# A change to a kernel

A Trainium2 kernel in Tile. Each change is traced through the code before it is run; then its result is given, and at the end why.

## The inputs

From the reference program:

~~~python
D_MODEL = 1024
BATCH = 1
SEQ = 256
DEPTH = 2
CHUNK = 64
N_A = DEPTH // 2
N_B = DEPTH - N_A
RET_HEADS = 4
RET_QK_DIM = D_MODEL // RET_HEADS
RET_V_DIM = 2 * D_MODEL // RET_HEADS
ROPE_BASE = 10000.0
FOX_HEADS = 16
FOX_HEAD_DIM = D_MODEL // FOX_HEADS
Q_BLOCK = 128
FORGET_BIAS = 3.0
D_FF = 2816
N_EXPERTS = 8
TOP_K = 2
D_FF_EXPERT = 3584
N_DENSE = (DEPTH + 1) // 2
N_MOE = DEPTH // 2
EPS = 1e-6
kernel_name = "yoco_retention_fox_moe_trunk"
_drawn_inputs = setup_inputs
def setup_inputs(seed: int = 0) -> dict:
    key = jax.random.key(seed)
    ks = jax.random.split(key, 32)
    D = D_MODEL
    f32 = jnp.float32
    def nrm(k, shape):
        return jax.random.normal(k, shape, f32)
    def w(k, shape, fan_in, scale=1.0):
        return nrm(k, shape) * (scale * fan_in ** -0.5)
    return {
        "x": nrm(ks[0], (BATCH, SEQ, D)),
        "c": nrm(ks[1], (BATCH, D)),
        "ada_w": w(ks[2], (DEPTH, D, 6 * D), D, 0.5),
        "ada_b": 0.02 * nrm(ks[3], (DEPTH, 6 * D)),
        "norm_g": 1.0 + 0.01 * nrm(ks[4], (DEPTH, 2, D)),
        "ret_w_in": w(ks[5], (N_A, D, 6 * D), D),
        "ret_w_o": w(ks[6], (N_A, 2 * D, D), 2 * D),
        "kv_ada_w": w(ks[7], (D, 2 * D), D, 0.5),
        "kv_ada_b": 0.02 * nrm(ks[8], (2 * D,)),
        "kv_norm_g": 1.0 + 0.01 * nrm(ks[9], (D,)),
        "fox_w_kv": w(ks[10], (D, 2 * D), D),
        "fox_w_f": w(ks[11], (D, FOX_HEADS), D),
        "fox_b_f": FORGET_BIAS + 0.1 * nrm(ks[12], (FOX_HEADS,)),
        "fox_w_qg": w(ks[13], (N_B, D, 2 * D), D),
        "fox_w_o": w(ks[14], (N_B, D, D), D),
        "ffn_w_gate": w(ks[15], (N_DENSE, D, D_FF), D),
        "ffn_w_up": w(ks[16], (N_DENSE, D, D_FF), D),
        "ffn_w_down": w(ks[17], (N_DENSE, D_FF, D), D_FF),
        "router_w": w(ks[18], (N_MOE, D, N_EXPERTS), D),
        "router_b": 0.01 * nrm(ks[19], (N_MOE, N_EXPERTS)),
        "moe_w_gate": w(ks[20], (N_MOE, N_EXPERTS, D, D_FF_EXPERT), D),
        "moe_w_up": w(ks[21], (N_MOE, N_EXPERTS, D, D_FF_EXPERT), D),
        "moe_w_down": w(ks[22], (N_MOE, N_EXPERTS, D_FF_EXPERT, D), D_FF_EXPERT),
        "final_ada_w": w(ks[23], (D, 2 * D), D, 0.5),
        "final_ada_b": 0.02 * nrm(ks[24], (2 * D,)),
        "final_norm_g": 1.0 + 0.01 * nrm(ks[25], (D,)),
    }
def setup_inputs(seed=0):
    import zlib
    import numpy as np
    out = dict(_drawn_inputs(seed))
    spreads = {}
    factors = {'norm_g': 4.051,
     'kv_ada_b': 7.619,
     'kv_norm_g': 8.0,
     'fox_w_f': 3.667,
     'fox_b_f': 8.0,
     'router_b': 4.41,
     'final_norm_g': 34.59,
     'final_ada_b': 2.995}
    for name, (base, spread) in spreads.items():
        noise = np.random.default_rng([zlib.crc32(name.encode()), seed]).standard_normal(out[name].shape)
        drawn = base * np.exp(spread * noise) if base else spread * noise
        out[name] = __import__('jax').numpy.asarray(drawn.astype(out[name].dtype))
    for name, factor in factors.items():
        out[name] = (out[name] * factor).astype(out[name].dtype)
    return out
~~~

## The kernel

This version passes the check below. Parts that the changes do not touch are left out, as marked.

~~~python
from contextlib import ExitStack
from functools import partial
import numpy as np
import concourse.bass as bass
import concourse.tile as tile
from concourse import mybir
from concourse._compat import with_exitstack
F32 = mybir.dt.float32
F32R = mybir.dt.float32r
I32 = mybir.dt.int32
AF = mybir.ActivationFunctionType
OP = mybir.AluOpType
AX = mybir.AxisListType
PSUM = bass.MemoryType.PSUM
D, S, KT, TT = 1024, 256, 8, 2
EPS = 1e-6
RH, CHUNK = 4, 64
FH = 16
DFF, NE, DFE = 2816, 8, 3584
NEG = -1e30
def constants():
    f = np.float32
# ... lines 23 to 41 left out
def trunk(ctx: ExitStack, tc: tile.TileContext, x, c, ada_w, ada_b, norm_g, ret_w_in, ret_w_o,
# ... lines 43 to 46 left out
    mm, vec, act = nc.tensor.matmul, nc.vector, nc.scalar
    def pool(name, bufs=1, **kw):
        return tc.tile_pool(name=name, bufs=bufs, reuse_waits="tile", **kw)
# ... lines 50 to 52 left out
    BANKS = {"mm": 4, "at": 4}
    def bank(shape, name="pm", tag="mm"):
        return ps.tile(shape, F32, tag=tag, bufs=BANKS[tag], name=name)
    def row_bcast(src, offset, n):
        return bass.AP(tensor=src.tensor, offset=src.offset + offset, ap=[[0, 128], [1, n]])
    def rearr(src, offset, pitch, kt, n):
        return bass.AP(tensor=src.tensor, offset=src.offset + offset,
                       ap=[[pitch, 128], [128 * pitch, kt], [1, n]])
    class Ring:
        def __init__(self, tag, dtype, n):
            self.tag, self.dtype, self.n = tag, dtype, 0
            self.base, self.more, self.phase = [(wp, n)], [], None
        def extend(self, p, n, phase):
            self.more, self.phase, self.n = [(p, n)], phase, 0
        def size(self, phase):
            return sum(k for _, k in self.slots(phase))
        def slots(self, phase):
            return (self.more if phase is not None and phase == self.phase else []) + self.base
        def tile(self, shape, phase=None):
            slots = self.slots(phase)
            i = self.n % sum(k for _, k in slots)
            self.n += 1
            for p, k in slots:
                if i < k:
                    return p.tile(shape, self.dtype, tag=self.tag, bufs=k, name=self.tag)
                i -= k
    NR, NW = 4, 6
    rawr, hir, lor = Ring("raw", F32, NR), Ring("whi", F32R, NW), Ring("wlo", F32R, NW)
    class Stream:
        def __init__(self):
            self.items, self.loaded, self.used, self.h = [], 0, 0, 0
            self.raws, self.made, self.spare = {}, [], 2
        def load(self, upto):
            while self.loaded < min(upto, len(self.items)):
                it = self.items[self.loaded]
                raw = rawr.tile(it["shape"], it.get("phase"))
                nc.sync.dma_start(raw, it["src"])
                self.raws[self.loaded] = raw
                self.loaded += 1
        def step(self, later):
# ... lines 93 to 107 left out
            hi = hir.tile(hs, it["phase"])
            act.copy(hi, part)
            lo = lor.tile(hs, it["phase"])
# ... lines 111 to 115 left out
        def done(self):
            del self.raws[self.used]
            self.used += 1
        def fill(self, spare, steps):
            later = []
            while self.used < len(self.items) and steps > 0:
                it = self.items[self.used]
                if "use" not in it and len(self.made) >= hir.size(it["phase"]) - spare:
                    break
                self.step(later)
                steps -= 1
            return later
        def half(self, steps=3):
            while not self.made:
                self.start()
            w = self.made.pop(0)
            later = self.fill(self.spare, steps)
            tick()
            for f in later:
                f()
            return w
        def start(self):
            later = []
            self.step(later)
            for f in later:
                f()
    stream = Stream()
    side, queue = [], []
    def tick():
        for g in side[::-1]:
            if next(g, "end") == "end":
                side.remove(g)
        if queue:
            g = queue.pop(0)
            if next(g, "end") != "end":
                side.append(g)
    def flush():
        while side or queue:
            tick()
    def split(hi, lo, src):
        act.copy(hi, src)
        vec.tensor_tensor(lo, src, hi.bitcast(F32), op=OP.subtract)
# ... lines 158 to 164 left out
    crow = xp.tile([8, 128], F32, name="crow")
    nc.sync.dma_start(crow, c.rearrange("b (k p) -> (b k) p", p=128))
    cm = keep.tile([128, 904], F32, name="cm")
    nc.sync.dma_start(cm[:, :256], misc[:, :256])
    ident, ones, tri, stri, iota = (cm[:, i * 128:(i + 1) * 128] for i in range(5))
    fmask, prio = cm[:, 640:896], cm[:, 896:904]
    xt = xp.tile([128, TT, D], F32, name="xt")
    nc.sync.dma_start(xt, x.rearrange("b (t p) d -> p (b t) d", p=128))
    invd = keep.tile([128, 1], F32, name="invd")
    vec.memset(invd, 1.0 / D)
    epsc = keep.tile([128, 1], F32, name="epsc")
    vec.memset(epsc, EPS)
    csil = keep.tile([128, KT], F32, name="csil")
    vcol = keep.tile([128, 152], F32, name="vcol")
    ng = lambda i: vcol[:, 112 + i * 8:120 + i * 8]
    kvg = vcol[:, 144:152]
    hT = np1.tile([128, KT, S], F32, name="hT")
    wf = keep.tile([128, KT, FH], F32, name="wf")
    bf = keep.tile([128, FH], F32, name="bf")
    rw = keep.tile([128, KT, NE], F32, name="rw")
    rb_ = keep.tile([NE, 1], F32, name="rb_")
    cols, rowp, early_rows = {}, [], []
    def ada_add(acc, raw, kt, kt0=0):
        if kt == kt0:
            vec.tensor_scalar(acc, raw[:, kt % 2, :], csil[:, kt:kt + 1], None, op0=OP.mult)
        else:
            vec.scalar_tensor_tensor(acc, raw[:, kt % 2, :], csil[:, kt:kt + 1], acc, op0=OP.mult, op1=OP.add)
    def ada_acc():
        return np1.tile([128, D], F32, tag="adaacc", bufs=4, name="adaacc")
    def ada_col(acc, key, bias):
# ... lines 195 to 199 left out
        t = keep.tile([128, 8], F32, name=f"ada_{key}")
# ... lines 201 to 204 left out
        vec.tensor_tensor(t, t, bias, op=OP.add)
        cols[key] = t
    def ada_row(acc, key, off, plus, times):
        t = keep.tile([128, D], F32, name=key)
        off_t = rowp[0].tile([128, D], F32, tag="rowb", name="rowb")
# ... lines 210 to 217 left out
        if times is not None:
            g = rowp[0].tile([128, D], F32, tag="rowb", name="rowg")
# ... lines 220 to 225 left out
    def col_sum(m, block, v, start, stop):
        if start and m % 4 == 0:
            pcs.append(bank([128, 4], name="pc", tag="at"))
        mm(pcs[m // 4][:, m % 4:m % 4 + 1], block, v, start=start and m % 4 == 0, stop=stop, skip_group_check=True)
    def first_items(name):
        src, off, pitch, _ = ada_src(0, name)
        acc = first[name] = ada_acc()
        on_pe = (0, 2) if name == "sh1" else ()
        def use(raw, kt):
            if kt in on_pe:
                for m in range(8):
                    col_sum(m, raw[:, kt % 2, m * 128:(m + 1) * 128], csil[:, kt:kt + 1], kt == on_pe[0], False)
                return
            if name == "sc1" or kt < KT - 2:
                ada_add(acc, raw, kt, 1 if 0 in on_pe else 0)
                return
            sl = slice(kt % 2 * 512, kt % 2 * 512 + 512)
            for k in range(2):
                vec.scalar_tensor_tensor(acc[:, sl], raw[:, k, sl], csil[:, KT - 2 + k:KT - 1 + k], acc[:, sl],
                                         op0=OP.mult, op1=OP.add)
        return [dict(src=rearr(src, off + s * 256 * pitch, pitch, 2, D), shape=[128, 2, D],
                     use=lambda raw, k, s=s: use(raw, 2 * s + k)) for s in range(4)]
    ADA = ("sh1", "sc1", "g1", "sh2", "sc2", "g2")
    def ada_src(l, name):
        i = ADA.index(name)
        return ada_w, l * D * 6 * D + i * D, 6 * D, vcol[:, l * 48 + i * 8:l * 48 + i * 8 + 8]
    kept = []
    def gap():
        if kept:
            g = kept.pop(0)
            next(g)
            next(g)
            queue.append(g)
            queue.extend(kept)
            kept.clear()
    def ada_items(src, offset, pitch, finish, keep_back=False, rows=False):
# ... lines 262 to 267 left out
                def late():
                    yield
                    yield
                    yield from finish(hold["acc"])
# ... lines 272 to 279 left out
    def ada_cols(l, name, keep_back=False):
        src, off, pitch, bias = ada_src(l, name)
        return ada_items(src, off, pitch, lambda acc: ada_col(acc, f"{name}_{l}", bias), keep_back)
    def kv_cols(i, key, keep_back=False):
        return ada_items(kv_ada_w, i * D, 2 * D,
                         lambda acc: ada_col(acc, key, vcol[:, 96 + i * 8:104 + i * 8]), keep_back)
    def rows(src, off, pitch, key, bias, plus, times):
        return ada_items(src, off, pitch, lambda acc: ada_row(acc, key, bias, plus, times), rows=True)
    def gain(key, g, name):
        t = keep.tile([128, KT], F32, name=name)
        vec.scalar_tensor_tensor(t, cols[key], 1.0, g, op0=OP.add, op1=OP.mult)
        return t
    K8, K4, K2 = ([128, KT, 256], "n"), ([128, 4, 512], "k"), ([128, 2, D], "n")
    def want(src, offset, pitch, kind, phase=None):
        shape, by = kind
        return [dict(src=rearr(src, offset, pitch, shape[1], shape[2]), shape=shape, by=by, phase=phase)]
    def want4(src, offset, pitch, phase=None):
        return sum((want(src, offset + hf * 512 * pitch, pitch, K4, phase) for hf in range(2)), [])
    def mixed(weights, others, lo, hi):
        res, done = [], 0
        for i, w in enumerate(weights):
            res.append(w)
            upto = min(len(others), max(0, -(-len(others) * (i + 1 - lo) // max(1, hi - lo))))
            res += others[done:upto]
            done = max(done, upto)
        return res + others[done:]
    NJ, EJ = DFF // 256, DFE // 512
# ... lines 307 to 346 left out
    def rsqrt(p, v, shape, name):
        iv = p.tile(shape, I32, name=name + "i", tag="rs_i", bufs=2)
        y = p.tile(shape, F32, name=name + "y", tag="rs_y", bufs=2)
        t = p.tile(shape, F32, name=name + "t", tag="rs_t", bufs=2)
        vec.tensor_scalar(iv, v.bitcast(I32), 1, None, op0=OP.logical_shift_right)
        vec.tensor_scalar(iv, iv, -1.0, 1597463007.0, op0=OP.mult, op1=OP.add)
        g = iv.bitcast(F32)
        for _ in range(3):
# ... lines 355 to 359 left out
    def newton(r, u, v):
        vec.reciprocal(r, v)
        vec.tensor_tensor(u, u, r, op=OP.mult)
        vec.tensor_tensor(u, u, r, op=OP.mult)
        vec.scalar_tensor_tensor(r, u, 1.5, r, op0=OP.add, op1=OP.mult)
    class Norm:
        def __init__(self, p):
            self.p, self.sq, self.n = p, [], 0
            self.st = bank([128, TT], name="st", tag="at")
            self.v = p.tile([128, TT], F32, name="nv")
        def square(self, kt):
            if kt == 0:
                act.activation(self.v[:, 0:1], epsc, AF.Sqrt)
            sq = self.p.tile([128, S], F32, tag="mt", bufs=8, name="sq")
            act.activation(sq, hT[:, kt, :], AF.Square)
            self.sq.append(sq)
        def sum(self, upto=KT):
            while self.n < min(upto, len(self.sq)):
                for t in range(TT):
                    mm(self.st[:, t:t + 1], self.sq[self.n][:, t * 128:(t + 1) * 128], invd,
                       start=(self.n == 0 and t == 0), stop=(self.n == KT - 1), skip_group_check=True)
                self.n += 1
        def finish(self, fillers=(gap, gap)):
# ... lines 383 to 387 left out
            r = p.tile([128, TT], F32, name="nr")
            u = p.tile([128, TT], F32, name="nu")
            vec.tensor_scalar(u, self.st, EPS, -0.5, op0=OP.add, op1=OP.mult)
            newton(r, u, v)
            dg = p.tile([128, TT, 128], F32, name="dg")
# ... lines 393 to 397 left out
        def modulate(self, g, sh, hi, lo=None):
            ts = []
            for kt in range(KT):
                t = self.p.tile([128, S], F32, tag="mt", bufs=8, name="mt")
# ... lines 402 to 411 left out
    def run(gen):
        for _ in gen:
            pass
    PASSES = ((0, 0), (1, 0), (0, 1))
    def proj_b(dst, xs, first=False):
        if first:
            w = [stream.half(), stream.half()]
# ... lines 419 to 430 left out
    def proj_a(dsts, w, xs, kt0, nk, first, last):
        for t, dst in enumerate(dsts):
            for k in range(nk):
                for i, (a, b) in enumerate(PASSES):
                    mm(dst, xs[b][:, kt0 + k, t * 128:t * 128 + 128], w[a][:, k, :],
                       start=(first and k == 0 and i == 0), stop=(last and k == nk - 1 and i == 2))
    def proj_a4(dsts, xs):
        for i in range(4):
            proj_a(dsts, stream.half(), xs, i * 2, 2, i == 0, i == 3)
# ... lines 440 to 455 left out
    def accs():
        return [bank([128, 2, S], name=f"acc{i}") for i in range(4)]
    vrow = xp.tile([128, 2, 128], F32, name="vrow")
# ... lines 459 to 467 left out
    for kt in range(0, KT, 2):
        px = bank([128, 2, S], name="px")
# ... lines 470 to 477 left out
    for _ in range(4):
# ... lines 479 to 484 left out
    for _ in range(5):
# ... lines 486 to 490 left out
    for _ in range(4):
# ... lines 492 to 494 left out
    with ExitStack() as st:
        rp = st.enter_context(rpool("rp"))
        ah = rp.tile([128, KT, S], F32R, name="ah")
        al = rp.tile([128, KT, S], F32R, name="al")
        sh = keep.tile([128, KT], F32, name="ada_sh1_0")
# ... lines 500 to 513 left out
        rot = rp.tile([128, 2, S], F32, name="rot")
# ... lines 515 to 517 left out
        def rotary(name, first=False):
            pq = bank([128, 2, S], name="pq")
            proj_b(pq, xs, first)
            t1 = rp.tile([128, 2, S], F32, tag="rt1", name="rt1")
            t2 = rp.tile([128, 2, S], F32, tag="rt2", name="rt2")
            q = rp.tile([128, 2, S], F32, tag=name, bufs=2, name=name)
            vec.tensor_tensor(t1, pq, rot[:, None, 0, :].to_broadcast([128, 2, S]), op=OP.mult)
            vec.tensor_tensor(t2, pq, rot[:, None, 1, :].to_broadcast([128, 2, S]), op=OP.mult)
            vec.tensor_tensor(q[:, 0, :], t1[:, 0, :], t2[:, 1, :], op=OP.subtract)
            vec.tensor_tensor(q[:, 1, :], t1[:, 1, :], t2[:, 0, :], op=OP.add)
            return q
        def token_major(name, fn):
            dst = [bank([128, 512], name="pa") for _ in range(TT)]
            proj_a4(dst, xs)
            o = rp.tile([128, TT, 512], F32, tag=name, bufs=2, name=name)
            for t in range(TT):
                act.activation(o[:, t, :], dst[t], fn)
            return o
        def mix(h, q, k, v, sg, dec):
# ... lines 537 to 541 left out
            sd = rp.tile([128, 384], F32, tag="sd", bufs=1, name="sd")
# ... lines 543 to 549 left out
            mv = rp.tile([128, TT, 2], F32, tag="mv", bufs=2, name="mv")
            for t in range(TT):
                bs = rp.tile([128, 6], F32, tag="bs", bufs=2, name="bs")
                vec.bn_stats(bs, po[t])
                vec.bn_aggr(mv[:, t, :], bs)
            var = rp.tile([128, TT], F32, tag="var", bufs=2, name="var")
# ... lines 556 to 564 left out
            zh = rp.tile([128, 4, S], F32R, tag="zh", bufs=3, name="zh")
            zl = rp.tile([128, 4, S], F32R, tag="zl", bufs=3, name="zl")
# ... lines 567 to 575 left out
        for h in range(RH):
# ... lines 577 to 582 left out
            dec = rp.tile([128, 384], F32, tag="dec", bufs=2, name="dec")
# ... lines 584 to 598 left out
    with ExitStack() as st:
        fp = st.enter_context(rpool("fp"))
        mh = fp.tile([128, KT, S], F32R, name="mh")
        ml = fp.tile([128, KT, S], F32R, name="ml")
# ... lines 603 to 606 left out
        for j in range(NJ + 1):
            if j < NJ:
                pg = bank([128, 2, S], name="pg", tag="at")
                proj_b(pg, xs, j == 0)
                hd = fp.tile([128, 2, S], F32, tag="hd", bufs=2, name="hd")
# ... lines 612 to 615 left out
                hh = fp.tile([128, 2, S], F32R, tag="hh", bufs=2, name="hh")
                hl = fp.tile([128, 2, S], F32R, tag="hl", bufs=2, name="hl")
# ... lines 618 to 626 left out
    with ExitStack() as st:
        xp2 = st.enter_context(rpool("xp2"))
        kh = xp2.tile([128, KT, S], F32R, tag="kh", name="kh")
        kl = xp2.tile([128, KT, S], F32R, tag="kl", name="kl")
        qh = xp2.tile([128, KT, S], F32R, name="qh")
        ql = xp2.tile([128, KT, S], F32R, name="ql")
# ... lines 633 to 638 left out
        Ft = xp2.tile(S3, F32, name="Ft")
        Fh = xp2.tile([FH, 384], F32R, name="Fh")
        Fl = xp2.tile([FH, 384], F32R, name="Fl")
        nsel = xp2.tile([FH, FH], F32R, name="nsel")
        wfh = xp2.tile([128, KT, FH], F32R, name="wfh")
        wfl = xp2.tile([128, KT, FH], F32R, name="wfl")
        def forget():
# ... lines 646 to 650 left out
            fT = xp2.tile([128, S], F32, tag="fz2", bufs=2, name="fT")[0:FH, :]
# ... lines 652 to 657 left out
            fz, fa, fe, fu, fl, fr = (xp2.tile(S3, F32, name=n) for n in ("fz", "fa", "fe", "fu", "fl", "fr"))
# ... lines 659 to 677 left out
            yield
            pF = bank(S3, name="pF", tag="at")
            mm(pF[:, 0, :], tri, fz[:, 0, :], start=True, stop=True)
            mm(pF[:, 1, :], ones, fz[:, 0, :], start=True, stop=False)
# ... lines 682 to 684 left out
            yield
            pFT = bank([FH, 384], name="pFT", tag="at")
            for i, t in enumerate((0, 0, 1)):
                nc.tensor.transpose(pFT[:, i * 128:(i + 1) * 128], Ft[:, t, :], ident)
            split(Fh, Fl, pFT)
            yield
        def early():
            yield from norm.modulate(Gq, cols["sh1_1"], qh, ql)
        kT = xp2.tile([128, KT, S], F32, name="fkT")
        def keys(j):
            pk = bank([128, 2, S], name="pk")
            proj_b(pk, kv, j == 0)
            act.copy(kT[:, 2 * j:2 * j + 2, :], pk)
        def queries(j):
            pk = bank([128, 2, S], name="pk")
            proj_b(pk, xs)
            q = xp2.tile([128, 2, S], F32, tag="fqT", bufs=2, name="fqT")
            act.activation(q, pk, AF.Copy, scale=0.125)
            return q
        def inverse(sg):
            yield
            for n in range(4):
                part = sg[:, n * 128:(n + 1) * 128]
                vec.tensor_scalar(part, part, 1.0, None, op0=OP.add)
                vec.reciprocal(part, part)
                yield
        def out_gates(j):
            pk = bank([128, 2, S], name="pk")
            proj_b(pk, xs)
            sg = xp2.tile([128, 2, S], F32, tag="fsg", bufs=2, name="fsg")
            act.activation(sg, pk, AF.Exp, scale=-1.0)
            sgs[j] = sg
            side.append(inverse(sg.rearrange("p k n -> p (k n)")))
        def values(n):
            dst = [bank([128, 512], name="pv2") for _ in range(TT)]
            proj_a4(dst, kv)
            for t in range(TT):
                act.copy(vv[:, t, n * 512:(n + 1) * 512], dst[t])
        sgs, os_ = {}, {}
        def head(h, q):
# ... lines 725 to 727 left out
            sel = nsel[:, h:h + 1].to_broadcast([FH, 128])
            pS = bank([128, 384], name="pS", tag="at")
            mm(pS, sel, Fh, start=True, stop=False, skip_group_check=True)
            mm(pS, sel, Fl, start=False, stop=False, skip_group_check=True)
            for t, sl in enumerate((slice(0, 128), slice(128, 384))):
                mm(pS[:, sl], q[b0:b0 + 64, i, t * 128:t * 128 + 128], kT[b0:b0 + 64, kt, 0:t * 128 + 128],
                   start=False, stop=True, skip_group_check=True)
            dm = xp2.tile([128, 384], F32, tag="dm", bufs=4, name="dm")
# ... lines 736 to 739 left out
            mx = xp2.tile([128, 2], F32, tag="mx", bufs=4, name="mx")
            vec.tensor_reduce(mx[:, 0:1], dm[:, 0:128], axis=AX.X, op=OP.max, negate=True)
            vec.tensor_reduce(mx[:, 1:2], dm[:, 128:384], axis=AX.X, op=OP.max, negate=True)
            sm = xp2.tile([128, 2], F32, tag="sm", bufs=4, name="sm")
# ... lines 744 to 749 left out
            yield
            pT = bank([128, 384], name="pT", tag="at")
            for b in range(3):
                nc.tensor.transpose(pT[:, b * 128:(b + 1) * 128], dm[:, b * 128:(b + 1) * 128], ident)
            pts = xp2.tile([128, 384], F32, tag="pts", bufs=2, name="pts")
            act.copy(pts, pT)
            yield
            if h % 2 == 0:
                os_[h // 2] = bank([128, S], name="oT", tag="at")
            oT = os_[h // 2]
            vs = slice(h * 64, h * 64 + 64)
# ... lines 761 to 763 left out
            if h % 2:
                z = xp2.tile([128, S], F32, tag="fz2", bufs=2, name="fz2")
                vec.tensor_tensor(z, oT, sgs[j][:, i, :], op=OP.mult)
                act.copy(fzh[:, h // 2, :], z)
                yield
                vec.tensor_tensor(fzl[:, h // 2, :], z, fzh[:, h // 2, :].bitcast(F32), op=OP.subtract)
            yield
        side.append(early())
        keys(0)
        split(wfh, wfl, wf)
        keys(1)
        keys(2)
        side.append(forget())
        keys(3)
        vv = xp2.tile([128, TT, D], F32, name="vv")
        values(0)
        values(1)
        fzh = xp2.tile([128, KT, S], F32R, tag="kh", name="fzh")
        fzl = xp2.tile([128, KT, S], F32R, tag="kl", name="fzl")
# ... lines 783 to 787 left out
        for j in range(4):
# ... lines 789 to 791 left out
            out_acc(acc, (fzh[:, 2 * j:2 * j + 2, :], fzl[:, 2 * j:2 * j + 2, :]), 2, j == 0, j == 3,
                    cols.get("g1_1"), norm)
    mo = ctx.enter_context(rpool("mo"))
    wp2 = ctx.enter_context(rpool("wp2"))
    rawr.extend(wp2, 5, "moe")
    mth = mo.tile([128, TT, D], F32R, name="mth")
    mtl = mo.tile([128, TT, D], F32R, name="mtl")
    htok = mo.tile([128, TT, D], F32, name="htok")
    gates = mo.tile([128, TT, NE], F32, name="gates")
    posm = mo.tile([128, TT, NE], F32, name="posm")
    flag = mo.tile([128, 1], I32, name="flag")
    stream.load(stream.used + rawr.size("moe"))
    with ExitStack() as st:
        rt = st.enter_context(rpool("rt"))
        strir, onesr = (rt.tile([128, 128], F32R, name=n) for n in ("strir", "onesr"))
        act.copy(strir, stri)
        act.copy(onesr, ones)
        phts = []
        def turn_h(t):
            for n in range(2):
                pm = bank([128, 4, 128], name="pht")
                for k in range(4):
                    nc.tensor.transpose(pm[:, k, :], hT[:, n * 4 + k, t * 128:(t + 1) * 128], ident)
                phts.append((htok[:, t, n * 512:(n + 1) * 512], pm.rearrange("p k n -> p (k n)")))
        norm.finish([partial(turn_h, 0), partial(turn_h, 1)])
        for dst, src in phts[:2]:
            act.copy(dst, src)
        m32 = rt.tile([128, KT, S], F32, name="m32")
        run(norm.modulate(gain("sc2_1", ng(3), "G11"), cols["sh2_1"], m32))
        for dst, src in phts[2:]:
            act.copy(dst, src)
        pl = bank([NE, S], name="pl", tag="at")
        for kt in range(KT):
            mm(pl, rw[:, kt, :], m32[:, kt, :], start=(kt == 0), stop=(kt == KT - 1))
        for f in stream.fill(0, 1):
            f()
        lgT = rt.tile([NE, S], F32, name="lgT")
        act.activation(lgT, pl, AF.Identity, bias=rb_)
        pms = []
        for t in range(TT):
            for n in range(2):
# ... lines 833 to 835 left out
                pm = pm.rearrange("p k n -> p (k n)")
                sl = slice(n * 512, (n + 1) * 512)
                act.copy(mth[:, t, sl], pm)
                pms.append((mtl[:, t, sl], pm, mth[:, t, sl].bitcast(F32)))
        sh3 = [128, TT, NE]
        b8 = lambda a: a[:, :, None].to_broadcast(sh3)
        lg = bank(sh3, name="lg", tag="at")
        for t in range(TT):
            nc.tensor.transpose(lg[:, t, :], lgT[:, t * 128:(t + 1) * 128], ident[0:NE, 0:NE])
        prb = prio[:, None, :].to_broadcast(sh3)
        def top(src, name):
            m = mo.tile([128, TT], F32, name=name + "m")
            vec.tensor_reduce(m, src, axis=AX.X, op=OP.max)
            eq = rt.tile(sh3, F32, name=name + "e")
            vec.tensor_tensor(eq, src, b8(m), op=OP.is_equal)
            vec.tensor_tensor(eq, eq, prb, op=OP.mult)
            pm_ = rt.tile([128, TT], F32, name=name + "p")
            vec.tensor_reduce(pm_, eq, axis=AX.X, op=OP.max)
            oh = mo.tile(sh3, F32, name=name + "o")
            vec.tensor_tensor(oh, eq, b8(pm_), op=OP.is_equal)
            return m, oh
        m1, oh1 = top(lg, "t1")
        lg2 = rt.tile(sh3, F32, name="lg2")
        vec.scalar_tensor_tensor(lg2, oh1, -3e38, lg, op0=OP.mult, op1=OP.add)
        m2, oh2 = top(lg2, "t2")
        sel = rt.tile(sh3, F32R, name="sel")
        vec.tensor_tensor(sel, oh1, oh2, op=OP.add)
        for o, pm, hi in pms[:2]:
            vec.tensor_tensor(o, pm, hi, op=OP.subtract)
        pc = bank([128, 3, NE], name="pcum", tag="at")
        mm(pc[:, 0, :], strir, sel[:, 0, :], start=True, stop=True)
        mm(pc[:, 1, :], onesr, sel[:, 0, :], start=True, stop=False)
        mm(pc[:, 1, :], strir, sel[:, 1, :], start=False, stop=True)
        mm(pc[:, 2, :], onesr, sel[:, 0, :], start=True, stop=False)
        mm(pc[:, 2, :], onesr, sel[:, 1, :], start=False, stop=True)
        vec.scalar_tensor_tensor(posm, pc[:, 0:2, :], 1.0, sel.bitcast(F32), op0=OP.add, op1=OP.mult)
        vec.tensor_scalar(posm, posm, -1.0, None, op0=OP.add)
        P0 = mo.tile([128, TT, 128], F32R, name="P0")
        for t in range(TT):
            vec.tensor_scalar(P0[:, t, :], iota, posm[:, t, 0:1], None, op0=OP.is_equal)
        for o, pm, hi in pms[2:]:
            vec.tensor_tensor(o, pm, hi, op=OP.subtract)
        for f in stream.fill(0, 4):
            f()
        cmax = rt.tile([128, 1], F32, name="cmax")
        vec.tensor_reduce(cmax, pc[:, 2, :], axis=AX.X, op=OP.max)
        vec.tensor_scalar(cmax, cmax, 128.0, None, op0=OP.is_gt)
        vec.tensor_copy(flag, cmax)
    def weigh():
        e2, g1 = (mo.tile([128, TT], F32, name=n) for n in ("e2", "g1"))
        vec.tensor_tensor(e2, m2, m1, op=OP.subtract)
        yield
        act.activation(e2, e2, AF.Exp)
        yield
        vec.tensor_scalar(g1, e2, 1.0, None, op0=OP.add)
        vec.reciprocal(g1, g1)
        vec.tensor_tensor(e2, e2, g1, op=OP.mult)
        t8 = mo.tile(sh3, F32, name="t8")
        vec.tensor_tensor(t8, oh2, b8(e2), op=OP.mult)
        vec.tensor_tensor(gates, oh1, b8(g1), op=OP.mult)
        vec.tensor_tensor(gates, gates, t8, op=OP.add)
        yield
    p1.close()
    g2row = cols["g2row"]
    with ExitStack() as st:
        ep = st.enter_context(pool("ep"))
        gh = ep.tile([128, TT, NE], F32R, name="gh")
        gl = ep.tile([128, TT, NE], F32R, name="gl")
        idr = ep.tile([128, 128], F32R, name="idr")
        act.copy(idr, ident)
        ex = {}
        def gather(e, P=None):
            if P is None:
                P = ep.tile([128, TT, 128], F32R, tag="P", bufs=1, name="P")
                for t in range(TT):
                    vec.tensor_scalar(P[:, t, :], iota, posm[:, t, e:e + 1], None, op0=OP.is_equal)
                yield
            xe = [ep.tile([128, KT, 128], F32R, tag=nm, bufs=2, name=nm) for nm in ("xeh", "xel")]
            ex[e] = d = {"x": xe}
            for i, (src, dst) in enumerate(zip((mth, mtl), xe)):
                for n in range(2):
                    px = bank([128, 4, 128], name="pxe", tag="at")
                    for k in range(4):
                        kt = n * 4 + k
                        for t in range(TT):
                            mm(px[:, k, :], src[:, t, kt * 128:(kt + 1) * 128], P[:, t, :],
                               start=(t == 0), stop=(t == 1))
                    act.copy(dst[:, n * 4:n * 4 + 4, :], px)
                    yield
            if e == 0:
                yield from weigh()
                split(gh, gl, gates)
                yield
            pPT = bank([128, S], name="pPT", tag="at")
            for t in range(TT):
                mm(pPT[:, t * 128:(t + 1) * 128], P[:, t, :], idr, start=True, stop=True)
            d["PT"] = ep.tile([128, S], F32R, tag="PT", bufs=2, name="PT")
            act.copy(d["PT"], pPT)
            yield
            pg = bank([128, 2, NE], name="pgs", tag="at")
            i = 0
            for t in range(TT):
                for g in (gh, gl):
                    mm(pg[:, 0, :], P[:, t, :], g[:, t, :], start=(i == 0), stop=(i == 3))
                    i += 1
            d["gs"] = ep.tile([128, 1], F32, tag="gs", bufs=2, name="gs")
            vec.tensor_copy(d["gs"], pg[:, 0, e:e + 1])
            yield
        def turn(e, j, hd, res):
            yield
            pT = bank([128, 4, 128], name="pTe", tag="at")
            for k in range(4):
                nc.tensor.transpose(pT[:, k, :], hd[:, k * 128:(k + 1) * 128], ident)
            hh = ep.tile([128, 4, 128], F32R, tag="ehh", bufs=2, name="ehh")
            hl = ep.tile([128, 4, 128], F32R, tag="ehl", bufs=2, name="ehl")
            split(hh, hl, pT)
            res += [hh, hl]
        yd = []
        def down(e, j, res):
            if j == 0:
                yd[:] = [bank([128, 512], name="yd", tag="at") for _ in range(2)]
            for hf in range(2):
                for n in range(2):
                    w = stream.half()
                    proj_a([yd[n]], w, res, hf * 2, 2, j == 0 and hf == 0, j == EJ - 1 and hf == 1)
            if j < EJ - 1:
                return
            yh = ep.tile([128, D], F32R, tag="yh", name="yh")
            yl = ep.tile([128, D], F32R, tag="yl", name="yl")
            ys = []
            for n in range(2):
                y = ep.tile([128, 512], F32, tag="y", bufs=2, name="y")
                vec.scalar_tensor_tensor(y, yd[n], ex[e]["gs"], g2row[:, n * 512:(n + 1) * 512],
                                         op0=OP.mult, op1=OP.mult)
                ys.append(y)
            for n, y in enumerate(ys):
                split(yh[:, n * 512:(n + 1) * 512], yl[:, n * 512:(n + 1) * 512], y)
            side.append(scatter(ex[e]["PT"], yh, yl))
        def scatter(PT, yh, yl):
            for n in range(2):
                sl = slice(n * 512, (n + 1) * 512)
                for t in range(TT):
                    yield
                    pz = bank([128, 512], name="psc", tag="at")
                    mm(pz, PT[:, t * 128:(t + 1) * 128], yh[:, sl], start=True, stop=False)
                    mm(pz, PT[:, t * 128:(t + 1) * 128], yl[:, sl], start=False, stop=True)
                    vec.tensor_tensor(htok[:, t, sl], htok[:, t, sl], pz, op=OP.add)
        g0 = gather(0, P0)
        for _ in range(4):
            next(g0)
        side.append(g0)
        todo = None
        for e in range(NE):
            for j in range(EJ):
                if j == EJ - 2 and e < NE - 1:
                    side.append(gather(e + 1))
                pgu = []
                last = e == NE - 1 and j == EJ - 1
                if last:
                    stream.spare = 5
                for _ in range(2):
                    pd = bank([128, 512], name="pgu")
                    proj_a4([pd], ex[e]["x"])
                    pgu.append(pd)
                    if len(pgu) == 1:
                        hd = ep.tile([128, 512], F32, tag="ehd", bufs=2, name="ehd")
# ... lines 1002 to 1004 left out
                if last:
                    side.append(turn(e, j, hd, res))
                if todo:
                    down(*todo)
                if not last:
                    side.append(turn(e, j, hd, res))
                todo = (e, j, res)
        flush()
# ... lines 1013 to 1016 left out
    with tc.If(rv > 0):
        overflow(tc, pool, bank, rawr, ident, iota, posm, gates, mth, mtl, htok, g2row, pick,
                 moe_w_gate, moe_w_up, moe_w_down)
    with ExitStack() as st:
        fn = st.enter_context(pool("fn"))
        ss, v, r, u = (fn.tile([128, TT], F32, name=n) for n in ("fss", "fv", "fr", "fu"))
        act.activation(v[:, 0:1], epsc, AF.Sqrt)
        os = []
        for t in range(TT):
            sq = fn.tile([128, D], F32, tag="fsq", bufs=2, name="fsq")
            act.activation(sq, htok[:, t, :], AF.Square, accum_out=ss[:, t:t + 1])
            o = fn.tile([128, D], F32, tag="fo", bufs=2, name="fo")
            vec.tensor_tensor(o, htok[:, t, :], cols["fscale"], op=OP.mult)
            os.append(o)
        act.activation(v, ss, AF.Sqrt, bias=epsc, scale=1.0 / D)
        vec.tensor_scalar(u, ss, -0.5 / D, -0.5 * EPS, op0=OP.mult, op1=OP.add)
        newton(r, u, v)
        for t, o in enumerate(os):
            for n in range(2):
                sl = slice(n * 512, (n + 1) * 512)
                vec.scalar_tensor_tensor(o[:, sl], o[:, sl], r[:, t:t + 1], cols["fshift"][:, sl],
                                         op0=OP.mult, op1=OP.add)
                nc.sync.dma_start(out[0, t * 128:(t + 1) * 128, sl], o[:, sl])
def overflow(tc, pool, bank, rawr, ident, iota, posm, gates, mth, mtl, htok, g2row, pick,
             moe_w_gate, moe_w_up, moe_w_down):
    nc = tc.nc
    mm, vec, act = nc.tensor.matmul, nc.vector, nc.scalar
    with ExitStack() as st:
        op = st.enter_context(pool("ov"))
        with tc.For_i(0, NE, 1) as e:
            pk = op.tile([128, NE], F32, name="o_pk")
            nc.sync.dma_start(pk, pick[bass.ds(e, 1), :, :].rearrange("o p e -> p (o e)"))
            pe = op.tile([128, TT], F32, name="o_pe")
            ge = op.tile([128, TT], F32, name="o_ge")
            sc = op.tile([128, TT, NE], F32, name="o_sc")
            for src, dst in ((posm, pe), (gates, ge)):
                vec.tensor_tensor(sc, src, pk[:, None, :].to_broadcast([128, TT, NE]), op=OP.mult)
                vec.tensor_reduce(dst, sc, axis=AX.X, op=OP.add)
            vec.tensor_scalar(pe, pe, -128.0, None, op0=OP.add)
            P = op.tile([128, TT, 128], F32, name="o_P")
            for t in range(TT):
                vec.tensor_scalar(P[:, t, :], iota, pe[:, t:t + 1], None, op0=OP.is_equal)
            pg = bank([128, 8], name="o_pg")
            for t in range(TT):
                mm(pg[:, 0:1], P[:, t, :], ge[:, t:t + 1], start=(t == 0), stop=(t == 1))
            gs = op.tile([128, 1], F32, name="o_gs")
            vec.tensor_copy(gs, pg[:, 0:1])
            PT = op.tile([128, S], F32, name="o_PT")
            pp = bank([128, S], name="o_pp")
            for t in range(TT):
                nc.tensor.transpose(pp[:, t * 128:(t + 1) * 128], P[:, t, :], ident)
            vec.tensor_copy(PT, pp)
            xe = op.tile([128, KT, 128], F32, name="o_xe")
            for n in range(2):
                px = bank([128, 4, 128], name="o_px")
                for k in range(4):
                    kt = n * 4 + k
                    i = 0
                    for t in range(TT):
                        for src in (mth, mtl):
                            mm(px[:, k, :], src[:, t, kt * 128:(kt + 1) * 128].bitcast(F32), P[:, t, :],
                               start=(i == 0), stop=(i == 3))
                            i += 1
                vec.tensor_copy(xe[:, n * 4:n * 4 + 4, :], px)
            y = op.tile([128, D], F32, name="o_y")
            vec.memset(y, 0.0)
            for j in range(DFE // 512):
                pgu = []
                for w_ in (moe_w_gate, moe_w_up):
                    pd = bank([128, 512], name="o_pd")
                    for hf in range(2):
                        w = rawr.tile([128, 4, 512])
# ... lines 1089 to 1091 left out
                        for k in range(4):
                            mm(pd, xe[:, hf * 4 + k, :], w[:, k, :], start=(hf == 0 and k == 0),
                               stop=(hf == 1 and k == 3))
                    pgu.append(pd)
                sg = op.tile([128, 512], F32, name="o_sg")
# ... lines 1097 to 1101 left out
                hT = op.tile([128, 4, 128], F32, name="o_hT")
                vec.tensor_copy(hT, pT)
                pd = [bank([128, 512], name="o_py") for _ in range(2)]
                for hf in range(2):
                    w = rawr.tile([128, 2, D])
                    nc.sync.dma_start(w, moe_w_down[0, bass.ds(e, 1), j * 512 + hf * 256:j * 512 + hf * 256 + 256, :]
                                      .rearrange("o (k p) n -> p (o k) n", p=128))
                    for n in range(2):
                        for k in range(2):
                            mm(pd[n], hT[:, hf * 2 + k, :], w[:, k, n * 512:(n + 1) * 512],
                               start=(hf == 0 and k == 0), stop=(hf == 1 and k == 1))
                for n in range(2):
                    sl = slice(n * 512, (n + 1) * 512)
# ... lines 1115 to 1122 left out
_INS = ["x", "c", "ada_w", "ada_b", "norm_g", "ret_w_in", "ret_w_o", "kv_ada_w", "kv_ada_b",
# ... lines 1124 to 1126 left out
def kernel(**inputs):
# ... lines 1128 to 1134 left out
    for name, a in data.items():
        a = np.ascontiguousarray(a)
        arrays[f"in_{name}_dram"] = a
        args.append(nc.dram_tensor(f"in_{name}_dram", a.shape, mybir.dt.from_np(a.dtype),
                                   kind="ExternalInput").ap())
    args.append(nc.dram_tensor("out_0_dram", (1, S, D), F32, kind="ExternalOutput").ap())
# ... lines 1141 to 1145 left out
~~~

## The check

Each version is built for the chip and then run in the instruction-level simulator with its race detector on. The run must end, and the outputs must be finite and agree with the reference within bounds. A version can fail by a data race, a semaphore race, a deadlock, NaN or inf, wrong values, a read of memory that it has not written, or a refusal by the build. The simulator fills memory that was never written with NaN and refuses most reads of bytes that still belong to an earlier tile. Tile gives a tile its slot at its first write; tiles of one tag take their slots in the order in which the code first writes them, while other ready work may be reordered; a deadlock over slots is found when the kernel is built. The race detector takes semaphore waits and drains, with what follows from them, as order. Queue order serves between TensorE's matmuls and transposes, except in the row-tile case below; on another engine it does not order a compute instruction's write after an earlier compute instruction's read, whatever the distance. It also counts as data races, when nothing orders them, two engines on one PSUM bank and 32-partition quadrant, reads included; two matmuls from different row tiles of one tiling mode into one bank and quadrant; and two Pool instructions in which different Q7 cores both read or both write the same 16 partitions, the cores being counted from each operand's start partition. A wait on an engine's compute instruction covers its earlier compute instructions. Most reads of SBUF or PSUM bytes last written under another tensor's name are refused, padding included.

## Change 1, to the kernel above

~~~diff
--- before.py
+++ after.py
@@ -870,9 +870,10 @@
         mm(pc[:, 2, :], onesr, sel[:, 1, :], start=False, stop=True)
         vec.scalar_tensor_tensor(posm, pc[:, 0:2, :], 1.0, sel.bitcast(F32), op0=OP.add, op1=OP.mult)
         vec.tensor_scalar(posm, posm, -1.0, None, op0=OP.add)
-        P0 = mo.tile([128, TT, 128], F32R, name="P0")
-        for t in range(TT):
-            vec.tensor_scalar(P0[:, t, :], iota, posm[:, t, 0:1], None, op0=OP.is_equal)
+        P0 = mo.tile([128, TT, 2, 128], F32R, name="P0")
+        for i in range(2):
+            for t in range(TT):
+                vec.tensor_scalar(P0[:, t, i, :], iota, posm[:, t, i:i + 1], None, op0=OP.is_equal)
         for o, pm, hi in pms[2:]:
             vec.tensor_tensor(o, pm, hi, op=OP.subtract)
         for f in stream.fill(0, 4):
@@ -899,48 +900,40 @@
     g2row = cols["g2row"]
     with ExitStack() as st:
         ep = st.enter_context(pool("ep"))
-        gh = ep.tile([128, TT, NE], F32R, name="gh")
-        gl = ep.tile([128, TT, NE], F32R, name="gl")
         idr = ep.tile([128, 128], F32R, name="idr")
         act.copy(idr, ident)
         ex = {}
         def gather(e, P=None):
+            pair = (e, e + 1)
             if P is None:
-                P = ep.tile([128, TT, 128], F32R, tag="P", bufs=1, name="P")
-                for t in range(TT):
-                    vec.tensor_scalar(P[:, t, :], iota, posm[:, t, e:e + 1], None, op0=OP.is_equal)
+                P = ep.tile([128, TT, 2, 128], F32R, tag="P", bufs=1, name="P")
+                for i in range(2):
+                    for t in range(TT):
+                        vec.tensor_scalar(P[:, t, i, :], iota, posm[:, t, e + i:e + i + 1], None, op0=OP.is_equal)
                 yield
-            xe = [ep.tile([128, KT, 128], F32R, tag=nm, bufs=2, name=nm) for nm in ("xeh", "xel")]
-            ex[e] = d = {"x": xe}
-            for i, (src, dst) in enumerate(zip((mth, mtl), xe)):
-                for n in range(2):
-                    px = bank([128, 4, 128], name="pxe", tag="at")
-                    for k in range(4):
-                        kt = n * 4 + k
+            xes = [[ep.tile([128, KT, 128], F32R, tag=nm, bufs=3, name=nm) for nm in ("xeh", "xel")] for _ in pair]
+            for i in range(2):
+                ex[e + i] = {"x": xes[i]}
+            for hl, src in enumerate((mth, mtl)):
+                for n in range(4):
+                    px = bank([128, 2, 2, 128], name="pxe", tag="at")
+                    for k in range(2):
+                        kt = n * 2 + k
                         for t in range(TT):
-                            mm(px[:, k, :], src[:, t, kt * 128:(kt + 1) * 128], P[:, t, :],
+                            mm(px[:, k], src[:, t, kt * 128:(kt + 1) * 128], P[:, t],
                                start=(t == 0), stop=(t == 1))
-                    act.copy(dst[:, n * 4:n * 4 + 4, :], px)
+                    for i in range(2):
+                        act.copy(xes[i][hl][:, n * 2:n * 2 + 2, :], px[:, :, i, :])
                     yield
             if e == 0:
                 yield from weigh()
-                split(gh, gl, gates)
+            for i in range(2):
+                pPT = bank([128, S], name="pPT", tag="at")
+                for t in range(TT):
+                    mm(pPT[:, t * 128:(t + 1) * 128], P[:, t, i, :], idr, start=True, stop=True)
+                PT = ex[e + i]["PT"] = ep.tile([128, S], F32R, tag="PT", bufs=4, name="PT")
+                act.copy(PT, pPT)
                 yield
-            pPT = bank([128, S], name="pPT", tag="at")
-            for t in range(TT):
-                mm(pPT[:, t * 128:(t + 1) * 128], P[:, t, :], idr, start=True, stop=True)
-            d["PT"] = ep.tile([128, S], F32R, tag="PT", bufs=2, name="PT")
-            act.copy(d["PT"], pPT)
-            yield
-            pg = bank([128, 2, NE], name="pgs", tag="at")
-            i = 0
-            for t in range(TT):
-                for g in (gh, gl):
-                    mm(pg[:, 0, :], P[:, t, :], g[:, t, :], start=(i == 0), stop=(i == 3))
-                    i += 1
-            d["gs"] = ep.tile([128, 1], F32, tag="gs", bufs=2, name="gs")
-            vec.tensor_copy(d["gs"], pg[:, 0, e:e + 1])
-            yield
         def turn(e, j, hd, res):
             yield
             pT = bank([128, 4, 128], name="pTe", tag="at")
@@ -965,13 +958,14 @@
             ys = []
             for n in range(2):
                 y = ep.tile([128, 512], F32, tag="y", bufs=2, name="y")
-                vec.scalar_tensor_tensor(y, yd[n], ex[e]["gs"], g2row[:, n * 512:(n + 1) * 512],
-                                         op0=OP.mult, op1=OP.mult)
+                vec.tensor_tensor(y, yd[n], g2row[:, n * 512:(n + 1) * 512], op=OP.mult)
                 ys.append(y)
             for n, y in enumerate(ys):
                 split(yh[:, n * 512:(n + 1) * 512], yl[:, n * 512:(n + 1) * 512], y)
-            side.append(scatter(ex[e]["PT"], yh, yl))
-        def scatter(PT, yh, yl):
+            side.append(scatter(e, yh, yl))
+        def scatter(e, yh, yl):
+            PT = ex[e]["PT"]
+            yield
             for n in range(2):
                 sl = slice(n * 512, (n + 1) * 512)
                 for t in range(TT):
@@ -979,15 +973,16 @@
                     pz = bank([128, 512], name="psc", tag="at")
                     mm(pz, PT[:, t * 128:(t + 1) * 128], yh[:, sl], start=True, stop=False)
                     mm(pz, PT[:, t * 128:(t + 1) * 128], yl[:, sl], start=False, stop=True)
-                    vec.tensor_tensor(htok[:, t, sl], htok[:, t, sl], pz, op=OP.add)
+                    vec.scalar_tensor_tensor(htok[:, t, sl], pz, gates[:, t, e:e + 1], htok[:, t, sl],
+                                             op0=OP.mult, op1=OP.add)
         g0 = gather(0, P0)
-        for _ in range(4):
+        for _ in range(8):
             next(g0)
         side.append(g0)
         todo = None
         for e in range(NE):
             for j in range(EJ):
-                if j == EJ - 2 and e < NE - 1:
+                if j == EJ - 3 and e % 2 and e < NE - 1:
                     side.append(gather(e + 1))
                 pgu = []
                 last = e == NE - 1 and j == EJ - 1
~~~

### Trace

1. Hunks in order.
 - `P0` in `mo` grows from [128, 2, 128] to [128, 2, 2, 128]; four compares fill it from `posm[:, t, i:i + 1]`.
 - `gh` and `gl` leave `ep`.
 - `gather` serves experts e and e+1. Tag `P` doubles. Tags `xeh` and `xel` go from 2 slots to 3. `pxe` becomes [128, 2, 2, 128] on tag `at`. `PT` goes from 2 slots to 4. `pgs` and `gs` go.
 - `down` multiplies `yd` by `g2row` only.
 - `scatter` takes e, yields once more, and applies `gates[:, t, e:e + 1]`.
 - Priming is 8 steps. The later gathers start at `j == EJ - 3` on odd e below 7.

2. Are the one-hot halves in the right place? `P0[:, t, i, :]` compares `iota` with column i of `posm`, and the first pair is (0, 1). Later trips use e+i with e = 2, 4, 6, so the last column is 7, within NE = 8. All 2·2·128 elements are written by four instructions before the gather matmuls are traced. This closes on the loop bounds.

3. Does the paired matmul fit and accumulate correctly? `px[:, k]` is [128, 2, 128], 256 fp32 columns, and `P[:, t]` is the matching contiguous [128, 2, 128]. The bank holds 2·2·128 = 512 fp32, exactly 2 KiB. For k = 0 the t = 0 matmul starts and t = 1 adds. Then k = 1 starts: by the Trainium skill's PSUM page a starting matmul clears bits over the bank and not data, and k = 0 is already complete. The finished sums survive. Loop n = 0..3 covers kt 0..7.

4. Who reads `px`? `px[:, :, i, :]` takes both k for expert i, and the destination is `n * 2:n * 2 + 2`. First trip fills kt 0–1, last kt 6–7, for both experts and both `hl`. Two ACT reads follow the PE writes through Tile's dependency. The operands are legal: PSUM source, SBUF F32R destination.

5. Do 8 priming steps finish x for expert 0? With P given there is no leading yield; 2·4 = 8 yields follow the copies. The eighth `next` stops after the last `xel` copy, so `ex[0]["x"]` and `ex[1]["x"]` are fully traced before the expert loop. `weigh` and the two PT blocks follow on ticks.

6. Three x slots for pairs: does a write wait on something later? Order of first writes per tag is e = 0, 1, 2, ..., giving slots 0, 1, 2, 0, 1, 2, 0, 1.
 - gather(2), begun at e = 1, j = 4: slot 2 is free, and e = 3 takes slot 0, whose reader, expert 0, is traced complete. Expert 1 keeps slot 1.
 - gather(4), at e = 3: slots 1 and 2, last read by experts 1 and 2. Expert 3 keeps slot 0.
 - gather(6), at e = 5: slots 0 and 1, last read by experts 3 and 4.
 No cycle appears.

7. Are ticks sufficient? After g0, a gather needs one step for P, 8 for x and 2 for PT, 11 yields plus the end. Each `half()` ticks once; one j calls 8 halves for gate and up and 4 in `down`. From j = 4 to 6 there are about 36 ticks, so `ex[e + 1]["x"]` is ready.

8. PT slots: four, in order 0, 1, 2, 3, 0, ... gather(4) rewrites slots 0 and 1 near the end of expert 3. Expert 1's `scatter` is appended after j = 0 of expert 2 and needs five yields, so its reads are earlier. `P` has one slot: gather(4) writes it long after gather(2)'s last PT matmul. `yh` and `yl` have about 84 ticks between scatters. The `at` tag has 4 banks, two held by `yd`; `pxe`, `pPT`, `pTe` and `psc` each release after their copies, subtract or add. No generator keeps one across a yield.

9. Is the gate moved correctly? Before, y was scaled per slot and then spread; `PT` maps each slot to its token, so scaling row t·128+p of `pz` by `gates[:, t, e]` is the same product. Tokens absent from e have a zero row in `pz`. `weigh` writes `gates` in g0, before the first `scatter`, which comes during expert 1. `scalar_tensor_tensor` has one PSUM tensor, one SBUF tensor and an SBUF pointer scalar, all from partition 0. `overflow` still reads `gates`, whose content is unchanged. No `gs`, `gh` or `gl` reader remains.

10. Space: can `ep` grow? The change adds 1024 bytes per partition in `mo`. In `ep`, `P` adds 1024, x 2·4096 = 8192 and `PT` 2048, less about 192 for `gh`, `gl` and `gs`. Growth is 12096 bytes, so the sum matters. Live during the expert loop, in bytes:
 - `wp`: raw 4·8192 = 32768; `whi` and `wlo` 6·4096 each, since a half is [128, 2, 512] or [128, 8, 128]. Total 81920.
 - `wp2`: 5·8192 = 40960.
 - `mo` after: three tiles of 8192, `P0` 2048, small tiles about 480. Total 27104.
 - `ep` after: x 24576, `P` 2048, `PT` 4096, `idr` 512, `ehh`/`ehl` 8192, `yh`/`yl` 8192, `y` 4096, `ehd` 4096. Total 55808.
 - `keep`: `cm` 3616, `vcol` 608, `wf` 512, `rw` 256, the rows `g2row`, `fscale`, `fshift` at 4096 each, small columns about 740. Total about 18020.
 The sum is about 223800.

11. What is the limit? The Trainium skill's SBUF page gives 224 KiB active and about 208 KiB usable after the descriptor scratch. The same sum for the passing version is about 211710, under by about 1.2 KiB. The changed sum is over by about 10.8 KiB. `p1.close()` has already run, so nothing from it is counted. The pools `wp`, `wp2`, `mo` and `keep` are all used inside or after the loop. Lines 1128 to 1134, which set up `kernel`, and the pool lines 50 to 52 are left out; a smaller scratch would leave up to 229376 bytes, where the new sum fits. The known figure favours an overflow.

12. Weighing. Indexing, accumulation, slot rotation, ticks and the moved gate all close. The open place is `bufs=3` for x with `bufs=4` for `PT` and doubled `P`, beside the untouched `rawr.extend(wp2, 5, "moe")`. Against 208 KiB the allocation in `ep` would be refused before any run. The uncertainty is the unseen scratch setting. The forecast is a build refusal for lack of SBUF space, with a pass as the alternative.

Verdict before the run: the build refuses it (chance of passing: 42 in 100).

### Result

The version was refused by the build.

~~~text
ValueError: Not enough space for pool "ep" with 54.5 kb per partition, max_allocated=0 in MemoryType.SB. There was 43.75 kb per partition left
  Pool allocated at kernel.py:902
  line 1137, in kernel: trunk(tc, *args)
~~~

## Trying a fix

Steps 10 and 11 found this: the counted 55808 bytes of `ep` are the message's 54.5 kb, against 43.75 kb (44800) left. At least 11008 bytes must go. A second `P`, the fourth `PT` slot and one `wp2` slot can go; the third x slot serves expert e.

~~~diff
--- before.py
+++ after.py
@@ -794,5 +794,5 @@
     mo = ctx.enter_context(rpool("mo"))
     wp2 = ctx.enter_context(rpool("wp2"))
-    rawr.extend(wp2, 5, "moe")
+    rawr.extend(wp2, 4, "moe")
     mth = mo.tile([128, TT, D], F32R, name="mth")
     mtl = mo.tile([128, TT, D], F32R, name="mtl")
@@ -904,8 +904,7 @@
         act.copy(idr, ident)
         ex = {}
-        def gather(e, P=None):
+        def gather(e, P):
             pair = (e, e + 1)
-            if P is None:
-                P = ep.tile([128, TT, 2, 128], F32R, tag="P", bufs=1, name="P")
+            if e:
                 for i in range(2):
                     for t in range(TT):
@@ -932,5 +931,5 @@
                 for t in range(TT):
                     mm(pPT[:, t * 128:(t + 1) * 128], P[:, t, i, :], idr, start=True, stop=True)
-                PT = ex[e + i]["PT"] = ep.tile([128, S], F32R, tag="PT", bufs=4, name="PT")
+                PT = ex[e + i]["PT"] = ep.tile([128, S], F32R, tag="PT", bufs=3, name="PT")
                 act.copy(PT, pPT)
                 yield
@@ -984,5 +983,5 @@
             for j in range(EJ):
                 if j == EJ - 3 and e % 2 and e < NE - 1:
-                    side.append(gather(e + 1))
+                    side.append(gather(e + 1, P0))
                 pgu = []
                 last = e == NE - 1 and j == EJ - 1
~~~

`ep` falls by 2048 + 1024 to 52736 bytes; the space left rises by 8192 to 52992, leaving 256 spare. Rewriting `P0` waits for the previous pair's matmuls, and each reused `PT` slot's `scatter` is traced earlier. The raw ring falls from nine to eight slots; left-out code may likely depend on it. Faults in the paired gather, hidden by the refusal, remain possible, but a pass is likelier. Chance of passing: 74 in 100.

The patched version passed the check.

The run confirms that `ep` now fits and that `P0`, three `PT` slots and eight raw slots satisfy this check; it was not run on a chip. The patch cures the fault for the check. It gives up one slot of weight prefetch, the fourth `PT` slot and a separate `P`, but keeps the paired gather. No hunk was tested alone. The left-out lines of `step` were not read, so only the passing run speaks for eight raw slots there.

## Why change 1 failed

The rule is the message's own: a pool must fit into the bytes per partition that the open pools leave. The Trainium skill's SBUF page, with about 208 KiB usable on trn2, agrees with it. Before the change `ep` needed about 44736 bytes and, with the smaller `P0`, had 45824, so about 1088 spare bytes protected these lines.

On a chip. The build refuses this version, so no program exists and nothing reaches a chip.

The trace in hindsight. The forecast was right, and by the real cause. Steps 10 and 11 decided it: the sum for `ep` is exact, and the estimated total exceeds about 208 KiB by about 10800 bytes, or about 10.55 KiB, against the true 10.75. Step 11 is wrong in the unit: its "about 10.8 KiB" is 10.8 thousand bytes. The slip does not change the verdict.

The sizes of `whi` and `wlo` rest on the left-out lines of `step`, and the number of `keep` rows rests on calls to `rows` that are left out. The result speaks for the smaller limit: the sum of step 10 outside `ep` is about 168004 bytes, and adding the 44800 left gives about 212804, close to 212992, so the larger limit of 229376 did not apply, unless left-out lines hold the difference of about 16 KiB.

The patched version ran the three x slots of step 6 and the gather's start of step 7 without a deadlock. The four `PT` slots and the separate `P` tile of step 8 were never run.

To carry over. When a change raises `bufs` or adds or enlarges tiles in any SBUF pool, add up in bytes the SBUF pools that are open together with it against about 208 KiB per partition. Growth in an earlier pool such as `mo` shrinks what a later one finds.
